# Two-layer mixer with mLSTM, retention and attention branches plus gated feed-forward

A Trainium2 kernel in Tile, and a series of changes to it. Each change is traced through the code, then its result is given.

The kernel runs two layers over six token tiles (four latent, two context); each layer feeds mLSTM, retention and attention branches, merges them, and ends in a convolutional gated feed-forward part. Projections are matmuls on the high and low F32R halves `xh`/`xl` into `psg` tiles, and they are evacuated by VectorE or ScalarE into SBUF or through `stg` tiles into DRAM tiles such as `dr_v`. `Mixer.run` drives a foreground generator and steps background generators (`finish`, `mlstm`, `retention`, `attention`), so the code order of instructions follows the names in `M.done`. TensorE keeps that code order under `manual_schedule`; the other engines are scheduled by tracked dependencies and by slot release. The residual `X` and the mLSTM operands `xin` share one slot of tag `X`, so layer 1 cannot write `xin` until `finish` of layer 0 has read the residual for the last time.

## The inputs

The reference program's inputs, by name, type and shape:

~~~text
x: float32 [1, 512, 1024]
c: float32 [1, 1024]
ctx: float32 [1, 256, 1024]
c_ctx: float32 [1024]
w_mod: float32 [2, 1024, 6144]
b_mod: float32 [2, 6144]
w_in: float32 [2, 1024, 6928]
b_in: float32 [2, 6928]
ret_decay_logit: float32 [2, 2, 4]
ret_gn_g: float32 [2, 512]
attn_qn_g: float32 [2, 64]
attn_kn_g: float32 [2, 64]
mlstm_gn_g: float32 [2, 512]
w_br_ret: float32 [2, 512, 1024]
w_br_att: float32 [2, 512, 1024]
w_br_mlstm: float32 [2, 512, 1024]
w_out: float32 [2, 1024, 1024]
ln1_g: float32 [2, 1024]
ln1_b: float32 [2, 1024]
w_up: float32 [2, 1024, 5632]
conv_w: float32 [2, 3, 5632]
conv_b: float32 [2, 5632]
w_down: float32 [2, 2816, 1024]
ln2_g: float32 [2, 1024]
ln2_b: float32 [2, 1024]
~~~

## The kernel

This version passes the check below. Parts that the changes do not touch are left out, as marked.

~~~python
import contextlib
import functools
import numpy as np
import concourse.bass as bass
import concourse.tile as tile
from concourse import mybir
F32 = mybir.dt.float32
F32R = mybir.dt.float32r
BF = mybir.dt.bfloat16
AF = mybir.ActivationFunctionType
OP = mybir.AluOpType
PSUM = bass.MemoryType.PSUM
DRAM = bass.MemoryType.DRAM
TCKW = dict(schedule_with_timeline_sim=True)
D = 1024
DEPTH = 2
SEQ = 512
CTX = 256
GRID_W = 64
D_FF = 2816
NF = D_FF // 128
EPS = 1e-6
ALPHA = (2.0 * DEPTH) ** 0.25
GROUPS = (5, 5, 6, 6)
GOFF = (0, 5, 10, 16)
O_QR, O_KR, O_VR, O_PR = 0, 256, 512, 1024
O_QA, O_KA, O_VA = 1536, 2048, 2176
O_QM, O_KM, O_VM, O_PM = 2304, 2560, 2816, 3328
O_LI, O_LF, O_G = 3840, 3848, 3856
FM_COLS = ([O_QM, O_QM + 128, O_KM, O_KM + 128] + [O_PM + 128 * i for i in range(4)]
           + [O_QR, O_QR + 128, O_KR, O_KR + 128] + [O_PR + 128 * i for i in range(4)]
           + [O_G + 128 * i for i in range(24)])
B_GL, B_QM, B_KM, B_PM, B_QR, B_KR, B_PR, B_G = 0, 1, 3, 5, 9, 11, 13, 17
TM_COLS = [O_VM, O_VM + 256, O_VR, O_VR + 256, O_QA, O_QA + 256, O_KA]
C_ID, C_DF, C_DB, C_TF, C_TB, C_PF, C_PB = [128 * i for i in range(7)]
C_SEL = 7 * 128
C_MF, C_MB = C_SEL + 512, C_SEL + 640
C_RF = C_MB + 128
C_COS = C_RF + 1024
C_SIN = C_COS + 256
C_POS = C_SIN + 256
C_ND = C_POS + 2
C_SM = C_ND + 4
C_END = C_SM + 2
# ... lines 45 to 83 left out
def layout(inputs):
    f = {k: np.asarray(v) for k, v in inputs.items()}
    A = {}
# ... lines 87 to 131 left out
def bc(ap, dim, n):
    shape = list(ap.shape)
    shape.insert(dim, n)
    return ap.unsqueeze(dim).to_broadcast(shape)
class Mixer:
    def __init__(self):
        self.t = 0.0
        self.bg = []
        self.done = set()
    def cost(self, us):
        self.t += us
    def add(self, gen, need=()):
        self.bg.append([gen, set(need), 0.0])
# ... lines 145 to 165 left out
    def run(self, fg):
        for need in fg:
            while self.step_bg(False):
                pass
            if need:
                while need not in self.done:
                    assert self.step_bg(True), need
        while self.bg:
            assert self.step_bg(True)
def program(nc, tc, I, OUT):
    from contextlib import ExitStack
    with ExitStack() as es:
        es.enter_context(tc.manual_schedule(engines={mybir.EngineType.PE}))
        _program(es, nc, tc, I, OUT)
def _program(es, nc, tc, I, OUT):
    V, S, G, SP = nc.vector, nc.scalar, nc.gpsimd, nc.sync
    M = Mixer()
    def mm(out, lhsT, rhs, **kw):
        n = 1
        for d in out.shape[1:]:
            n *= d
        r = {F32: 1.7, BF: 0.43}.get(rhs.dtype, 0.425 if n >= 256 else 1.7)
        M.cost(n * r / 1e3)
        nc.tensor.matmul(out, lhsT, rhs, **kw)
    def tr(out, in_):
        M.cost(0.107)
        nc.tensor.transpose(out, in_, ident)
    cst = es.enter_context(tc.tile_pool(name="cst", bufs=1))
    wp = es.enter_context(tc.tile_pool(name="wp", bufs=2))
    xp = es.enter_context(tc.tile_pool(name="xp", bufs=1))
    sp = es.enter_context(tc.tile_pool(name="sp", bufs=1))
    psg = es.enter_context(tc.tile_pool(name="psg", bufs=3, space=PSUM))
    psp = es.enter_context(tc.tile_pool(name="psp", bufs=5, space=PSUM))
    dr = es.enter_context(tc.tile_pool(name="dr", bufs=1, space=DRAM))
    def St(name="s", dt=F32):
        return sp.tile([128, 774], dt, name=name, tag="S", bufs=16)
    def Ht(name="h", dt=F32):
        return sp.tile([128, 512], dt, name=name, tag="H", bufs=12)
    def Xt(name="xres"):
        return sp.tile([128, 6192], F32, name=name, tag="X", bufs=1)
    def stg(name="stg"):
        return wp.tile([128, 768], F32, name=name, tag="stg", bufs=3)
    def small(n, name="sm"):
        return sp.tile([128, 24], F32, name=name, tag="small", bufs=19)[:, :n]
    def pt(name="p"):
        return psp.tile([128, 512], F32, name=name, tag="p")
    def gt(name="g"):
        return psg.tile([128, 512], F32, name=name, tag="g")
    def ctile(shape, name, dt=F32, bufs=1):
        return cst.tile(shape, dt, name=name, tag=name, bufs=bufs)
# ... lines 216 to 253 left out
    dr_x = dr.tile([6, 128, D], F32, name="dr_x")
    dr_g = dr.tile([24, 128, 768], F32, name="dr_g")
    dr_p = [dr.tile([128, 6, 4, 128], F32, name=f"dr_p{i}") for i in range(2)]
    dr_y = [dr.tile([128, 6, 4, 128], F32, name=f"dr_y{i}") for i in range(3)]
    dr_q = [dr.tile([128, 768], F32, name=f"dr_q{i}") for i in range(4)]
    dr_v = [dr.tile([128, 6, 128], F32, name=f"dr_v{i}") for i in range(4)]
    dr_a = dr.tile([6, 128, 768], F32, name="dr_a")
    def wload(src, n=1024):
        raw = wp.tile([128, 1024], F32, name="raw", tag="raw", bufs=5)
        with tc.high_priority():
            SP.dma_start(out=raw[:, :n], in_=src)
        return raw
    def wblock(src, n=1024):
        raw = wload(src, n)
        h = wp.tile([128, 1024], F32R, name="wh", tag="wh", bufs=2)
        l = wp.tile([128, 1024], F32R, name="wl", tag="wl", bufs=2)
        with tc.high_priority():
            S.copy(h[:, :n], raw[:, :n])
            V.tensor_tensor(l[:, :n], raw[:, :n], h[:, :n].bitcast(F32), op=OP.subtract)
        return h, l
    mod_tail = []
    def flush_mod():
        while mod_tail:
            l, idx, q, part = mod_tail.pop(0)
            pm = pt("pm")
            for i in range(2):
                mm(pm[:, 2 * i:2 * i + 2], part[:, 128 * i:128 * i + 128], selm, start=True, stop=True)
            V.scalar_tensor_tensor(modc[l][:, idx, 2 * q:2 * q + 2], pm[:, :4].rearrange("p (k s) -> p k s", s=2),
                                   1.0 if idx in (1, 4) else 0.0,
                                   bc(bmodT[l][:, 8 * idx + 2 * q:8 * idx + 2 * q + 2], 2, 2), op0=OP.add, op1=OP.add)
    def mod_unit(l, idx, q):
# ... lines 285 to 291 left out
        part = wp.tile([128, 256], F32, name="part", tag="part", bufs=2)
# ... lines 293 to 295 left out
    def tmod(l, idx, n=1):
        for _ in range(n):
            if modq and modq[0][:2] <= (l, idx):
                mod_unit(*modq.pop(0))
    def need_mod(l, idx):
        while modq and modq[0][:2] <= (l, idx):
            mod_unit(*modq.pop(0))
        if any(e[:2] <= (l, idx) for e in mod_tail):
            flush_mod()
    def gate_rows(rows, l, idx, nstream, key):
        need_mod(l, idx)
        pend = []
# ... lines 308 to 316 left out
        for r, dg in pend:
# ... lines 318 to 322 left out
            yield 1
        M.done.add(key)
    def bc_rows(src):
        r = []
        for hf in range(2):
            t = Ht("lnrow")
            SP.dma_start(out=t, in_=src[512 * hf:512 * hf + 512].unsqueeze(0).to_broadcast([128, 512]))
            r.append(t)
        return r
    def rstd_of(var, n, scale=1.0):
        t = small(n, "veps")
        V.tensor_scalar(t, var, scale, EPS, op0=OP.mult, op1=OP.add)
        r = small(n, "rstd")
        G.tensor_tensor(r, t, mhalf[:, :n], op=OP.pow)
        return r
    def stats(pieces):
        st = small(6 * len(pieces), "bst")
        for i, a in enumerate(pieces):
            V.bn_stats(st[:, 6 * i:6 * i + 6], a)
        mv = small(2, "mv")
        V.bn_aggr(mv, st)
        return mv, rstd_of(mv[:, 1:2], 1)
# ... lines 345 to 363 left out
    def new_xT():
        return (xp.tile([128, 8, 768], F32R, name="xh", tag="xh"), xp.tile([128, 8, 768], F32R, name="xl", tag="xl"))
    def fm(blk, xh, xl, segs, evac, nk=8, kb=0, co=0, w=128):
        h, l = blk
        n = nk * 3
        for a, b in segs:
            g = gt()
            i = 0
            for wt, xts in ((h, (xh, xl)), (l, (xh,))):
                for k in range(nk):
                    for xt in xts:
                        mm(g[:, :b - a], wt[:, k * w + co:k * w + co + 128], xt[:, kb + k, a:b], start=(i == 0), stop=(i == n - 1))
                        i += 1
                    if i % 6 == 0:
                        yield
            evac(g[:, :b - a], a, b)
# ... lines 380 to 403 left out
    def x_lhs(xh, xl):
        return lambda k, t, lo: (xl if lo else xh)[:, k, 128 * t:128 * t + 128]
    def evac_bias(out, g, bcol, scale=1.0):
        S.activation(out, g, AF.Identity, bias=bcol, scale=scale)
# ... lines 408 to 420 left out
    def readout(yn, br, c):
        gch = Ht("gch")
        SP.dma_start(out=gch, in_=dr_p[br][:, c].rearrange("p f t -> p (f t)"))
        p = pt("pyt")
        for h in range(4):
            tr(p[:, 128 * h:128 * h + 128], yn[:, 128 * h:128 * h + 128])
        V.tensor_tensor(gch, p, gch, op=OP.mult)
        SP.dma_start(out=dr_y[br][:, c].rearrange("p f t -> p (f t)"), in_=gch)
# ... lines 429 to 479 left out
    def scores(km, qm, c):
        ps = [pt("pSe"), pt("pSo")]
        for h in range(4):
            j, r0 = h // 2, 64 * (h % 2)
            mm(ps[h % 2][:, 128 * j:128 * j + 128], km[j][r0:r0 + 64, 128 * c:128 * c + 128],
               qm[j][r0:r0 + 64, 128 * c:128 * c + 128], start=True, stop=True)
        return ps
    def mlstm_rows(gl, bfm):
        li, xx, aa, bb, ea, mm_ = St("li"), St("xx"), St("aa"), St("bb"), St("ea"), St("mm")
        for g, a, b in gl:
            evac_bias(li[0:36, a:b], g[0:36], bfm[0:36, B_GL:B_GL + 1])
            evac_bias(xx[0:36, a:b], g[64:100], bfm[64:100, B_GL:B_GL + 1])
        return li, xx, aa, bb, ea, mm_
    def mlstm(l, tiles, qm, km, vm, chunks, nq):
# ... lines 494 to 553 left out
        C = []
# ... lines 555 to 571 left out
        def expo(c):
            for d in range(2):
                V.tensor_tensor(rf[64 + 32 * d:68 + 32 * d, d].rearrange("p (h t) -> p h t", h=4),
                                bc(mx[32 * d:32 * d + 4, 128 * c:128 * c + 128], 1, 4), bc(nd[32 * d:32 * d + 4], 2, 128),
                                op=OP.mult)
# ... lines 577 to 662 left out
    def retention(l, chunks, nq):
        qt, mask, kt, cd = ret_tables(l)
        qr, kr, vr = [], [], []
        for i in range(2):
            t = St("kr")
            SP.dma_start(out=t[:, :768], in_=dr_q[2 + i])
            kr.append(t)
        for i in range(4):
            t = St("vr")
            SP.dma_start(out=t[:, :768], in_=dr_v[i].rearrange("p c e -> p (c e)"))
            vr.append(t)
        for i in range(2):
            t = St("qr")
            SP.dma_start(out=t[:, :nq], in_=dr_q[i][:, :nq])
            qr.append(t)
        yield 11
        C = []
        yield from states(C, kr, vr, 128, lambda c, d: kt[:, d], lambda h, c: cd[:, h:h + 1])
        qd = []
        nch = nq // 128
        for h in range(4):
            j, r0 = h // 2, 64 * (h % 2)
            q = St("qdr")
            for d in range(2):
                V.tensor_tensor(q[64 * d:64 * d + 64, :nq].rearrange("p (c t) -> p c t", c=nch),
                                qr[j][r0:r0 + 64, :nq].rearrange("p (c t) -> p c t", c=nch),
                                bc(qt[r0:r0 + 64, d, j], 1, nch), op=OP.mult)
            qd.append(q)
        def stage_a(c):
            ps = scores(kr, qr, c)
            P_ = Ht("Pr")
            P4 = P_.rearrange("p (j i t) -> p j i t", j=2, i=2)
            m4 = mask.rearrange("p (j i) t -> p j i t", i=2)
            for i in range(2):
                V.tensor_tensor(P4[:, :, i, :], ps[i][:, :256].rearrange("p (j t) -> p j t", j=2), m4[:, :, i, :],
                                op=OP.mult)
            return P_
        def stage_b(c, P_):
            cs = slice(128 * c, 128 * c + 128)
            po = pt("pO")
            for h in range(4):
                j, i = divmod(h, 2)
                mm(po[:, 128 * h:128 * h + 128], P_[:, 128 * h:128 * h + 128], vr[h][:, 128 * c:128 * c + 128],
                   start=True, stop=False)
                mm(po[:, 128 * h:128 * h + 128], qd[h][:, cs], C[j][c // 3][:, c % 3, i, :], start=False, stop=True)
            return head_norm(po.rearrange("p (h e) -> p h e", h=4))
        yield 6
        P_ = stage_a(chunks[0])
        prev = None
        for i, c in enumerate(chunks):
            yield 2.0
            Pn = stage_a(chunks[i + 1]) if i + 1 < len(chunks) else None
            if prev:
                readout(prev[0], 1, prev[1])
            prev = (stage_b(c, P_), c)
            P_ = Pn
        yield 4.5
        readout(prev[0], 1, prev[1])
        M.done.add(f"r{l}")
# ... lines 722 to 738 left out
    def attention(l, qtiles, ydir):
        g, Cg, Sg = rope_tables(l)
        Vt = St("va")
        KH = [St("KH", F32R) for _ in range(2)]
        KL = [St("KL", F32R) for _ in range(2)]
# ... lines 744 to 773 left out
        def whole(gen):
            try:
                while True:
                    next(gen)
            except StopIteration as e:
                return e.value
# ... lines 780 to 800 left out
        def prep(t):
            return normed(t, 0, 8, 0)
        def stack(qn):
# ... lines 804 to 806 left out
            Q = [Ht("Qe", F32R), Ht("Qo", F32R)]
# ... lines 808 to 843 left out
        def flip(pe, segs):
            PT = St("PT")
            for a, b in segs:
                pq = pt("pPT")
                for kk in range((b - a) // 128):
                    tr(pq[:, 128 * kk:128 * kk + 128], pe[:, a + 128 * kk:a + 128 * kk + 128])
                S.copy(PT[:, a:b], pq[:, :b - a])
            return PT
        def av(po, PTs, j, k0):
            for kt in range(k0, 6):
                for i in range(2):
                    gi = (2 * j + i) // 4
                    mm(po[64 * i:64 * i + 64, 128 * j:128 * j + 128],
                       Vt[:, 128 * kt + 64 * gi:128 * kt + 64 * gi + 64], PTs[i][:, 128 * kt:128 * kt + 128],
                       start=(kt == k0), stop=(kt == 5))
            M.cost(-0.1 * (6 - k0))
# ... lines 860 to 862 left out
        Q = {qtiles[0]: stack(qn)}
# ... lines 864 to 903 left out
    def brow(l, i):
        t = wp.tile([128, 256], F32, name="brow", tag="brow", bufs=1)
        SP.dma_start(out=t, in_=I["btm"][l, i].unsqueeze(0).to_broadcast([128, 256]))
        return t
    def xsrc(l, t):
        if l == 0:
            return I["x"][128 * t:128 * t + 128] if t < 4 else I["ctx"][128 * (t - 4):128 * (t - 4) + 128]
        return dr_x[t]
    def start_x(xh, xl):
        order = (4, 5, 0, 1, 2, 3)
        xts = {}
        def load(t):
            xt = xts[t] = [Ht("xt"), Ht("xt")]
            src = xsrc(0, t)
            for hf in range(2):
                SP.dma_start(out=xt[hf], in_=src[:, 512 * hf:512 * hf + 512])
        def norm(t):
            xt = xts[t]
            mv, r = stats(xt)
            nb = small(1, "nb")
            V.scalar_tensor_tensor(nb, mv[:, 0:1], -1.0, r, op0=OP.mult, op1=OP.mult)
            for hf in range(2):
                S.activation(xt[hf], xt[hf], AF.Identity, scale=r, bias=nb)
        for t in order[:5]:
            load(t)
        yield 0
        for t in order[:5]:
            norm(t)
        for hf in range(2):
            if hf:
                yield "mods"
            for t in order:
                to_xT(xts[t], t, xh, xl, modc[0], 0, int(t >= 4), (hf,))
                M.done.add(f"x0.0.{t}.{hf}")
                if not hf and t == 4:
                    load(3)
                    norm(3)
                yield 0 if hf else 0.5
    def finish(key, X, xslot, gname, bname, l, tiles, emit, xT=None, mc=None, sidx=0, mi=None):
        lg, lb = bc_rows(I[gname][l]), bc_rows(I[bname][l])
        prev = None
        def post(t, xn):
            need_mod(*mi[:2])
            tmod(*mi[2:])
            to_xT(xn, t, xT[0], xT[1], mc, sidx, int(t >= 4))
            M.done.add(f"{key}.{t}")
        for t in tiles:
            yield f"{key}.acc{t}"
            if prev:
                post(*prev)
                prev = None
            pc = [X[:, xslot(t), 512 * hf:512 * hf + 512] for hf in range(2)]
            mv = small(2, "mv")
            V.bn_aggr(mv, bst[:, t])
            r = rstd_of(mv[:, 1:2], 1)
            sm = small(4, "lnsum")
            for hf in range(2):
                V.scalar_tensor_tensor(pc[hf], pc[hf], mv[:, 0:1], lg[hf], op0=OP.subtract, op1=OP.mult)
                V.scalar_tensor_tensor(pc[hf], pc[hf], r, lb[hf], op0=OP.mult, op1=OP.add, accum_out=sm[:, hf:hf + 1])
                if emit:
                    emit(t, hf)
            if xT is None:
                continue
            nb, nm = small(1, "nb"), small(1, "nm")
            V.tensor_scalar(nm, sm[:, 0:1], sm[:, 1:2], -1.0 / 32768, op0=OP.add, op1=OP.mult)
            xn = [Ht("xn"), Ht("xn")]
            for hf in range(2):
                S.activation(xn[hf], pc[hf], AF.Square, scale=1.0 / 32, bias=nm, accum_out=sm[:, 2 + hf:3 + hf])
            ve, r = small(1, "veps"), small(1, "rstd")
            V.scalar_tensor_tensor(ve, sm[:, 2:3], EPS, sm[:, 3:4], op0=OP.add, op1=OP.add)
            G.tensor_tensor(r, ve, mhalf[:, :1], op=OP.pow)
            V.scalar_tensor_tensor(nb, nm, 32.0, r, op0=OP.mult, op1=OP.mult)
            for hf in range(2):
                S.activation(xn[hf], pc[hf], AF.Identity, scale=r, bias=nb)
            prev = (t, xn)
            yield 9.0
        if prev:
            post(*prev)
        M.done.add(f"{key}.end")
    def accumulate(l, X, xslot, ts, g, q, rows, first, final):
        hf, co = divmod(q, 2)
        i = 0
        while i < len(ts):
            n = 1
            while i + n < len(ts) and (ts[i + n] >= 4) == (ts[i] >= 4):
                n += 1
            t = ts[i]
            tmp = stg()
            t3 = tmp[:, :256 * n].rearrange("p (t c) -> p t c", c=256)
            V.tensor_tensor(t3, g[:, i:i + n], bc(rows[int(t >= 4)][hf][:, 256 * co:256 * co + 256], 1, n), op=OP.mult)
            xs = X[:, xslot(t):xslot(t) + n, 256 * q:256 * q + 256]
            V.scalar_tensor_tensor(xs, xs, ALPHA if first else 1.0, t3, op0=OP.mult, op1=OP.add)
            if final:
                for u in range(t, t + n):
                    V.bn_stats(bst[:, u, 6 * q:6 * q + 6], X[:, xslot(u), 256 * q:256 * q + 256])
            i += n
    LAT, ALL = ((0, 512),), ((0, 512), (512, 768))
    def layer(l, xT, key):
        last = l == DEPTH - 1
        nq = 512 if last else 768
        qseg = LAT if last else ALL
        nqt = nq // 128
        chunks = tuple(range(nqt))
        xh, xl = xT
        bfm = ctile([128, 41], "bfm", bufs=2)
        SP.dma_start(out=bfm, in_=I["bfm"][l])
        bq = ctile([128, 41], "bq", bufs=2)
        V.tensor_scalar(bq, bfm, 0.125, None, op0=OP.mult)
        bh = ctile([128, 41], "bh", bufs=2)
        V.tensor_scalar(bh, bfm, 0.5, None, op0=OP.mult)
        gn = ctile([128, 8], "gn", bufs=2)
        SP.dma_start(out=gn, in_=I["gnT"][l])
        gnh = ctile([128, 8], "gnh", bufs=2)
        V.tensor_scalar(gnh, gn, 0.5, None, op0=OP.mult)
        conv = ctile([128, 2 * NF, 4], "conv")
        SP.dma_start(out=conv.rearrange("p a b -> p (a b)"), in_=I["convT"][l])
        def tm_in(i, evac, tiles, hook=None):
            b = brow(l, i)
            yield from tm([I["wtm"][l, i, 0], I["wtm"][l, i, 1]], x_lhs(xh, xl), tiles, (4, 4), lambda ts, g: evac(ts, g, b), hook)
        xin = Xt("xin")
        vm = [xin[:, 774 * h:774 * h + 774] for h in range(4)]
        km_ = [xin[:, 3096 + 768 * i:3864 + 768 * i] for i in range(2)]
        qm_ = [xin[:, 4632 + 768 * i:5400 + 768 * i] for i in range(2)]
        for h in range(4):
            G.memset(vm[h].rearrange("p (c e) -> p c e", c=6)[:, :, 128:129], 1.0)
        def ev_vm(i):
            def ev(ts, g, b):
                for hh in range(2):
                    V.tensor_tensor(vm[2 * i + hh].rearrange("p (c e) -> p c e", c=6)[:, ts[0]:ts[0] + len(ts), 0:128],
                                    g[:, :, 128 * hh:128 * hh + 128], bc(b[:, 128 * hh:128 * hh + 128], 1, len(ts)), op=OP.add)
            return ev
        glt = St("glt")
        G.memset(glt[:, :768], 0.0)
        def tm_vmg(tiles):
            b = brow(l, 1)
            put = ev_vm(1)
            def ev(ts, g):
                put(ts, g[:, :, 0:256], b)
                V.tensor_copy(glt[:, 128 * ts[0]:128 * ts[0] + 128].rearrange("p (a e) -> p a e", a=4)[:, :, 0:4],
                              g[:, 0, 256:272].rearrange("p (a e) -> p a e", a=4))
            cuts = (0, 816, 1632, 2176)
            yield from tm([I["wvg"][l][:, a:b] for a, b in zip(cuts, cuts[1:])], x_lhs(xh, xl), tiles, (3, 3, 2), ev, w=272)
        def ev_vr(i):
            def ev(ts, g, b):
                t = stg()
                n = len(ts)
                t3 = t[:, :256 * n].rearrange("p (t c) -> p t c", c=256)
                V.tensor_tensor(t3, g, bc(b, 1, n), op=OP.add)
                for hh in range(2):
                    SP.dma_start(out=dr_v[2 * i + hh][:, ts[0]:ts[0] + n], in_=t3[:, :, 128 * hh:128 * hh + 128])
            return ev
        def ev_a(i):
            def ev(ts, g, b):
                t = stg()
                n = len(ts)
                t3 = t[:, :256 * n].rearrange("p (t c) -> p t c", c=256)
                V.tensor_tensor(t3, g, bc(b, 1, n), op=OP.add)
                c0 = (0, 256, 512)[i]
                for ti in range(n):
                    SP.dma_start(out=dr_a[ts[ti]][:, c0:c0 + 256], in_=t3[:, ti])
            return ev
        def first_tiles(hf, ts):
            if not hf and ts[0] == 4:
                mod_unit(0, 1, 2)
            for t in ts:
                yield f"{key}.{t}.{hf}"
            if not hf and ts[0] == 4:
                mod_unit(0, 0, 2)
            if not hf and ts[0] == 2:
                mod_unit(0, 0, 3)
                flush_mod()
                M.done.add("mods")
            if not hf and ts[0] == 0:
                mod_unit(0, 1, 3)
        if l == 0:
            yield from tm_in(0, ev_vm(0), (4, 5, 0, 1, 2, 3), first_tiles)
            for ts in ((4, 5, 0), (1, 2, 3)):
                yield from tm_vmg(ts)
        else:
            for t in (4, 5):
                yield f"{key}.{t}"
            for i in range(2):
                yield from tm_in(2 + i, ev_vr(i), (4, 5))
            for t in (0, 1):
                yield f"{key}.{t}"
            for i in range(2):
                yield from tm_in(2 + i, ev_vr(i), (0, 1))
            for t in (2, 3):
                yield f"{key}.{t}"
            yield from tm_in(0, ev_vm(0), (4, 5, 0, 1, 2, 3))
            for ts in ((4, 5, 0), (1, 2, 3)):
                yield from tm_vmg(ts)
        qm, km = [], []
        for i in range(2):
            t = km_[i]
            km.append(t)
            if i:
                gl = []
                for a, b in ALL:
                    p = pt("pgl")
                    for c in range(a, b, 128):
                        tr(p[:, c - a:c - a + 128], glt[:, c:c + 128])
                    gl.append((p[:, :b - a], a, b))
                M.add(mlstm(l, mlstm_rows(gl, bfm), qm, km, vm, chunks, nq))
            yield from fm(wblock(I["wfm"][l, B_KM - 1 + i]), xh, xl, ALL,
                          lambda g, a, b: evac_bias(t[:, a:b], g, bq[:, B_KM + i:B_KM + i + 1], scale=0.125))
        for i in range(2):
            t = qm_[i]
            qm.append(t)
            yield from fm(wblock(I["wfm"][l, B_QM - 1 + i]), xh, xl, qseg,
                          lambda g, a, b: evac_bias(t[:, a:b], g, bfm[:, B_QM + i:B_QM + i + 1]))
        M.done.add("vm")
        def p_gate(br, f):
            col = (B_PM if br == 0 else B_PR) + f
            def ev(g, a, b):
                t = stg()
                n = b - a
                S.activation(t[:, :n], g, AF.Tanh, scale=0.5, bias=bh[:, col:col + 1])
                if br == 0:
                    V.tensor_scalar(t[:, :n], t[:, :n], 1.0, gnh[:, f:f + 1], op0=OP.add, op1=OP.mult)
                else:
                    u = stg()
                    V.tensor_scalar(u[:, :n], g, bfm[:, col:col + 1], gnh[:, 4 + f:5 + f], op0=OP.add, op1=OP.mult)
                    V.scalar_tensor_tensor(t[:, :n], t[:, :n], 1.0, u[:, :n], op0=OP.add, op1=OP.mult)
                SP.dma_start(out=dr_p[br][:, a // 128:b // 128, f, :], in_=t[:, :n].rearrange("p (c t) -> p c t", t=128))
            yield from fm(wblock(I["wfm"][l, col - 1]), xh, xl, qseg, ev)
        for f in range(4):
            yield from p_gate(0, f)
            tmod(0, 4)
        M.done.add("pm")
        for i in range(2):
            def ev(g, a, b):
                t = stg()
                evac_bias(t[:, :b - a], g, bq[:, B_KR + i:B_KR + i + 1], scale=0.125)
                SP.dma_start(out=dr_q[2 + i][:, a:b], in_=t[:, :b - a])
            yield from fm(wblock(I["wfm"][l, B_KR - 1 + i]), xh, xl, ALL, ev)
            tmod(0, 4)
        for i in range(2):
            def ev(g, a, b):
                t = stg()
                evac_bias(t[:, :b - a], g, bfm[:, B_QR + i:B_QR + i + 1])
                SP.dma_start(out=dr_q[i][:, a:b], in_=t[:, :b - a])
            yield from fm(wblock(I["wfm"][l, B_QR - 1 + i]), xh, xl, qseg, ev)
            tmod(0, 4)
        for i in range(2):
            yield from tm_in(2 + i, ev_vr(i), (2, 3) if l else (0, 1, 2, 3, 4, 5))
        for f in range(4):
            yield from p_gate(1, f)
        M.add(retention(l, chunks, nq), [f"m{l}"])
        yield from tm_in(6, ev_a(2), (0, 1, 2, 3, 4, 5))
        for i in (0, 1):
            yield from tm_in(4 + i, ev_a(i), tuple(range(nqt)))
        M.done.add("qa")
        ydir = []
        M.add(attention(l, chunks, ydir), [f"r{l}"])
        for f in range(24):
            def ev(g, a, b):
                t = stg()
                S.activation(t[:, :b - a], g, AF.Tanh, scale=0.5, bias=bh[:, B_G + f:B_G + f + 1])
                SP.dma_start(out=dr_g[f][:, a:b], in_=t[:, :b - a])
            yield from fm(wblock(I["wfm"][l, B_G - 1 + f]), xh, xl, qseg, ev)
        yh, yl = new_xT()
        def yprep(bi):
            for k in range(4):
                t = stg()
                kk = 4 * (bi % 2) + k
                SP.dma_start(out=t[:, :nq].rearrange("p (c t) -> p c t", t=128), in_=dr_y[bi][:, :nqt, k, :])
                S.copy(yh[:, kk, :nq], t[:, :nq])
                V.tensor_tensor(yl[:, kk, :nq], t[:, :nq], yh[:, kk, :nq].bitcast(F32), op=OP.subtract)
        def yatt(t, y):
            c = slice(128 * t, 128 * t + 128)
            y3 = y.rearrange("p (f t) -> p f t", f=4)
            S.copy(yh[:, 0:4, c], y3)
            V.tensor_tensor(yl[:, 0:4, c], y3, yh[:, 0:4, c].bitcast(F32), op=OP.subtract)
        def yatt_load(t):
            y = stg()[:, :512]
            SP.dma_start(out=y, in_=dr_y[2][:, t].rearrange("p f t -> p (f t)"))
            yatt(t, y)
        zt = None
        zh, zl = [None] * 8, [None] * 8
        def zv(f, a, b):
            if not last:
                return zt[:, 768 * f + a:768 * f + b]
            if b - a == 256:
                o = 8 * a + 256 * f
                return zt[:, o:o + 256]
            return zt[:, :4096].rearrange("p (s f c) -> p f s c", s=2, f=8)[:, f]
        def split(x):
            return x.rearrange("p (s c) -> p s c", c=256) if last and x.shape[1] == 512 else x
        def merge(bi, segs):
            nonlocal zt
            gi0 = (16, 0, 8)[bi]
            lo, hi = segs[0][0], segs[-1][1]
            for q in range(4):
                blk = wblock(I["wbr"][l, bi, q])
                if bi == 0 and q == 1:
                    yprep(1)
                if bi == 1 and yold:
                    yatt_load(yold.pop(0))
                    if yold:
                        yatt_load(yold.pop(0))
                for i in range(2):
                    f = 2 * q + i
                    gs = stg()
                    SP.dma_start(out=gs[:, lo:hi], in_=dr_g[gi0 + f][:, lo:hi])
                    if zt is None:
                        zt = Xt("z")
                    def ev(g, a, b):
                        z = zv(f, a, b)
                        if bi == 0:
                            V.scalar_tensor_tensor(z, split(gs[:, a:b]), 1.0, split(g), op0=OP.add, op1=OP.mult)
                        else:
                            V.scalar_tensor_tensor(gs[:, a:b], gs[:, a:b], 1.0, g, op0=OP.add, op1=OP.mult)
                            V.tensor_tensor(z, z, split(gs[:, a:b]), op=OP.add)
                    yield from fm(blk, yh, yl, segs, ev, nk=4, kb=4 * (bi % 2), co=128 * i, w=256)
                    if bi == 2:
                        if last:
                            zh[f], zl[f] = yh[:, f, 512:768], yl[:, f, 512:768]
                        else:
                            zh[f], zl[f] = St("zh", F32R)[:, :768], St("zl", F32R)[:, :768]
                        z = zv(f, lo, hi)
                        S.activation(zh[f], z, AF.Copy, scale=0.5)
                        V.scalar_tensor_tensor(zl[f], z, 0.5, zh[f].bitcast(F32), op0=OP.mult, op1=OP.subtract)
        trips = ((0, 1), (2, 3)) if last else ((4, 5, 0), (1, 2, 3))
        aparts = trips if last else (chunks,)
        asegs = ((0, 256), (256, 512)) if last else ((0, 768),)
        xslot = (lambda t: t + 2 if t > 1 else t) if last else (lambda t: t)
        key = f"f{l}"
        lt = (0, 1, 2, 3) if last else (4, 5, 0, 1, 2, 3)
        hT = None
        X = None
        rows = []
        yold = []
        yield f"r{l}"
        yprep(0)
        tmod(0, 4, 4)
        yield from merge(0, qseg)
        ydir.append(yatt)
        yold.extend(t for t in chunks if f"a{l}.{t}" in M.done)
        yield from merge(1, qseg)
        assert not yold
        M.add(gate_rows(rows, l, 2, 1 if last else 2, f"g2{l}"))
        for pi, ats in enumerate(aparts):
            yield f"a{l}.{ats[-1]}"
            yield from merge(2, (asegs[pi],) if last else qseg)
            tlo = asegs[pi][0] if last else 0
            z_lhs = lambda k, t, lo: (zl if lo else zh)[k][:, 128 * t - tlo:128 * t - tlo + 128]
            if pi == 0:
                X = (zt if last else Xt())[:, :6144].rearrange("p (t c) -> p t c", t=6)
                yield f"g2{l}"
                hT = (yh, yl) if last else new_xT()
                M.add(finish(key, X, xslot, "ln1_g", "ln1_b", l, lt, None, hT, modc[l], 3, (l, 4, 1, 5, 1) if last else (0, 4, 1, 1, 2)), [f"a{l}"])
            for ts in ((ats,) if last else trips):
                for t in ts:
                    SP.dma_start(out=X[:, xslot(t)], in_=xsrc(l, t))
            for ts in ((ats,) if last else trips):
                for q in range(4):
                    yield from tm([I["wout"][l, q, 0], I["wout"][l, q, 1]], z_lhs, ts, (4, 4),
                                  lambda tt, g: accumulate(l, X, xslot, tt, g, q, rows, True, True))
                M.done.update(f"{key}.acc{t}" for t in ts)
        hh, hl = hT
        key2 = f"x{l + 1}"
        def conv3(jj, t, g, a, b, edge):
            S.activation(t[:, a:b], g, AF.Identity, bias=conv[:, jj, 3:4], scale=conv[:, jj, 1:2])
            V.scalar_tensor_tensor(t[:, a + 1:b], g[:, :b - a - 1], conv[:, jj, 0:1], t[:, a + 1:b], op0=OP.mult, op1=OP.add)
            V.scalar_tensor_tensor(t[:, a:b - 1], g[:, 1:b - a], conv[:, jj, 2:3], t[:, a:b - 1], op0=OP.mult, op1=OP.add)
            if edge is not None and a == 0:
                V.tensor_copy(edge[:, 0:1], t[:, b - 1:b])
                V.tensor_copy(edge[:, 1:2], g[:, b - 1:b])
            if edge is not None and a > 0:
                V.scalar_tensor_tensor(t[:, a - 1:a], g[:, 0:1], conv[:, jj, 2:3], edge[:, 0:1], op0=OP.mult, op1=OP.add)
                V.scalar_tensor_tensor(t[:, a:a + 1], edge[:, 1:2], conv[:, jj, 0:1], t[:, a:a + 1], op0=OP.mult, op1=OP.add)
        edges = ctile([128, 2, GROUPS[0], 2], "edges") if last else None
        for gr, (go, gnum) in enumerate(zip(GOFF, GROUPS)):
            ah, al = [], []
            passes = [qseg]
            if gr == 0:
                passes = [((0, 256),), ((256, 512),)] if last else [((512, 768),), LAT]
            for pi, segs in enumerate(passes):
                if gr == 0:
                    for t in range(segs[0][0] // 128, segs[0][1] // 128):
                        yield f"{key}.{t}"
                for jn, j in enumerate(range(go, go + gnum)):
                    tt = []
                    lo, hi = segs[0][0], segs[-1][1]
                    cut = gr == 0 and last
                    for half, jj in enumerate((j, NF + j)):
                        t = stg("tc")
                        edge = edges[:, half, jn] if cut else None
                        yield from fm(wblock(I["wup"][l, jj]), hh, hl, segs,
                                      lambda g, a, b: conv3(jj, t, g, a, b, edge))
                        tt.append(t)
                        if gr and not last:
                            tmod(1, 1)
                    if cut:
                        lo, hi = (0, 255) if pi == 0 else (255, 512)
                    S.activation(tt[1][:, lo:hi], tt[1][:, lo:hi], AF.Silu)
                    V.tensor_tensor(tt[0][:, lo:hi], tt[0][:, lo:hi], tt[1][:, lo:hi], op=OP.mult)
                    if pi == 0:
                        ah.append(St("ah", F32R))
                        al.append(St("al", F32R))
                    ahi = S.copy(ah[jn][:, lo:hi], tt[0][:, lo:hi])
                    ali = V.tensor_tensor(al[jn][:, lo:hi], tt[0][:, lo:hi], ah[jn][:, lo:hi].bitcast(F32), op=OP.subtract)
                    if gr == 0 and pi == len(passes) - 1 and jn == gnum - 2:
                        rows = []
                        M.add(gate_rows(rows, l, 5, 1 if last else 2, f"g5{l}"))
            alh = lambda k, t, lo: (al if lo else ah)[k][:, 128 * t:128 * t + 128]
            final = gr == len(GROUPS) - 1
            if final:
                if last:
                    def emit(t, hf):
                        c = slice(512 * hf, 512 * hf + 512)
                        SP.dma_start(out=OUT[128 * t:128 * t + 128, c], in_=X[:, xslot(t), c])
                    M.add(finish(key2, X, xslot, "ln2_g", "ln2_b", l, lt, emit))
                else:
                    def emit(t, hf):
                        if hf:
                            SP.dma_start(out=dr_x[t], in_=X[:, xslot(t)])
                    nx = new_xT()
                    M.add(finish(key2, X, xslot, "ln2_g", "ln2_b", l, lt, emit, nx, modc[l + 1], 0, (1, 1, 1, 4, 2)))
            if gr == 0:
                yield f"g5{l}"
            kept = {}
            def keep(q, si, src):
                if (q, si) not in kept:
                    if len(kept) < 2:
                        kept[q, si] = wblock(src, src.shape[1])
                    else:
                        n = src.shape[1]
                        o = 1536 * q + 1024 * si
                        raw = wload(src, n)
                        h, m = (x.rearrange("p a b -> p (a b)")[:, o:o + n] for x in (hh, hl))
                        with tc.issue_after(ahi.ins):
                            S.copy(h, raw[:, :n])
                        with tc.issue_after(ali.ins):
                            V.tensor_tensor(m, raw[:, :n], h.bitcast(F32), op=OP.subtract)
                        kept[q, si] = h, m
                return kept[q, si]
            for ts in (((0, 1), (2,), (3,)) if final and last else trips if final else (tuple(range(nqt)),)):
                for q in range(4):
                    n0 = gnum - 2
                    srcs = [I["wdn"][l, q][:, go:go + n0].rearrange("p k c -> p (k c)"),
                            I["wdn"][l, q][:, go + n0:go + gnum].rearrange("p k c -> p (k c)")]
                    if final and last:
                        srcs = [functools.partial(keep, q, si, src) for si, src in enumerate(srcs)]
                    yield from tm(srcs, alh, ts, (n0, 2), lambda tt, g: accumulate(l, X, xslot, tt, g, q, rows, gr == 0, final))
                if final:
                    M.done.update(f"{key2}.acc{t}" for t in ts)
        if not last:
            M.done -= {"vm", "pm", "qa"}
            yield from layer(l + 1, nx, key2)
    def top():
        xT = new_xT()
        sx = start_x(*xT)
        next(sx)
        for q in range(2):
            for i in (1, 0):
                mod_unit(0, i, q)
        flush_mod()
        M.add(sx)
        late_consts()
        yield from layer(0, xT, "x0.0")
    M.run(top())
def kernel(**inputs):
    import concourse.bacc as _bacc
    from concourse.bass_utils import run_bass_kernel_spmd as _run
    A = layout(inputs)
    nc = _bacc.Bacc("TRN2", target_bir_lowering=False, num_devices=1)
    I = {k: nc.dram_tensor(f"in_{k}_dram", a.shape, mybir.dt.from_np(a.dtype), kind="ExternalInput").ap() for k, a in A.items()}
    out = nc.dram_tensor("out_0_dram", (1, SEQ, D), F32, kind="ExternalOutput").ap()
    with tile.TileContext(nc, **TCKW) as tc:
        program(nc, tc, I, out[0])
    r = _run(nc, [{f"in_{k}_dram": a for k, a in A.items()}], core_ids=[0])
    return r.results[0]["out_0_dram"]
~~~

## The check

Each version is built for the chip and then run in the instruction-level simulator with its race detector on. The run must end, and the outputs must be finite and agree with the reference within bounds. A version can fail by a data race (a PSUM bank conflict among them), a semaphore race, a deadlock, NaN or inf, wrong values, a read of memory that it has not written, or a refusal by the build. The simulator fills memory that was never written with NaN and refuses most reads of bytes that still belong to an earlier tile. Tile gives a tile its slot at its first write; tiles of one tag take their slots in the order in which the code first writes them, while other ready work may be reordered; a deadlock over slots is found when the kernel is built.

## Change 1, to the kernel above

~~~diff
--- before.py
+++ after.py
@@ -1146,7 +1146,7 @@
             yield from fm(wblock(I["wfm"][l, B_QR - 1 + i]), xh, xl, qseg, ev)
             tmod(0, 4)
         for i in range(2):
-            yield from tm_in(2 + i, ev_vr(i), (2, 3) if l else (0, 1, 2, 3, 4, 5))
+            yield from tm_in(2 + i, ev_vr(i), (0, 1, 2, 3) if l else (0, 1, 2, 3, 4, 5))
         for f in range(4):
             yield from p_gate(1, f)
         M.add(retention(l, chunks, nq), [f"m{l}"])
~~~

In the second layer, the late value projection of the retention branch now runs over token tiles 0 to 3 instead of 2 and 3, so tiles 0 and 1 are projected a second time. Two things are to be checked: whether both writes of tiles 0 and 1 into `dr_v` land before `retention` loads them, and whether `xh` and `xl` still hold those tiles at the late `tm_in`.

`ev_vr` puts the biased projection into a `stg` tile and sends it by `SP.dma_start(out=dr_v[2 * i + hh][:, ts[0]:ts[0] + n], ...)`. For tiles 0 and 1 of layer 1 this runs twice, from the same weights, bias row, `xh` and `xl`, so both writes carry equal values. `dr_v` holds tiles of pool `dr`, so overlapping accesses are tracked. `M.add(retention(l, chunks, nq), [f"m{l}"])` follows the late loop, and a generator's body runs only when stepped, so the loads are traced after both writes. They wait on the writes' completion semaphores, the only order between DMAs that the Trainium skill (DMA: Bandwidth & Descriptors) grants. The layer writes 4, 5 early, 0, 1 twice and 2, 3 late.

`xh` and `xl` have one slot each in `xp`. All six `x1` marks are awaited before `ev_vm`. The next `new_xT()` is `yh, yl = new_xT()`, below the late `tm_in`, and its first write waits until the late matmuls have read the old pair. The late evacuation reads the bias row and takes a `stg` slot; it never touches `X`.

Verdict: it passes the check.

Result: the version passed the check.

## Change 2, to the kernel above

~~~diff
--- before.py
+++ after.py
@@ -1080,18 +1080,10 @@
             for ts in ((4, 5, 0), (1, 2, 3)):
                 yield from tm_vmg(ts)
         else:
-            for t in (4, 5):
-                yield f"{key}.{t}"
-            for i in range(2):
-                yield from tm_in(2 + i, ev_vr(i), (4, 5))
-            for t in (0, 1):
-                yield f"{key}.{t}"
-            for i in range(2):
-                yield from tm_in(2 + i, ev_vr(i), (0, 1))
-            for t in (2, 3):
-                yield f"{key}.{t}"
-            yield from tm_in(0, ev_vm(0), (4, 5, 0, 1, 2, 3))
-            for ts in ((4, 5, 0), (1, 2, 3)):
+            for ts in ((4, 5), (0, 1), (2, 3)):
+                for t in ts:
+                    yield f"{key}.{t}"
+                yield from tm_in(0, ev_vm(0), ts)
                 yield from tm_vmg(ts)
         qm, km = [], []
         for i in range(2):
@@ -1229,7 +1221,7 @@
         asegs = ((0, 256), (256, 512)) if last else ((0, 768),)
         xslot = (lambda t: t + 2 if t > 1 else t) if last else (lambda t: t)
         key = f"f{l}"
-        lt = (0, 1, 2, 3) if last else (4, 5, 0, 1, 2, 3)
+        lt = (0, 1, 2, 3) if last else (4, 5, 3, 0, 1, 2)
         hT = None
         X = None
         rows = []
~~~

The second layer's early `ev_vr` projections give way to `tm_in(0, ev_vm(0), ts)` and `tm_vmg(ts)` on tile pairs, and the first layer's `lt` puts tile 3 third. Two things are to be checked: whether all six tiles of `dr_v` receive this layer's values before `retention` reads them, and whether `finish`, following `lt`, can release `X` while the pairs hold `psg` slots.

`dr_v` is made once in `_program`, four DRAM tiles of shape `[128, 6, 128]`, and both layers use it. Layer 0 fills all six token tiles. In layer 1 the early `ev_vr` calls on (4, 5) and (0, 1) are gone, and the late call passes `(2, 3) if l else (0, 1, 2, 3, 4, 5)`. This layer therefore writes two of six tiles, yet `retention` loads the whole of `dr_v[i]`, 768 columns. Tiles 0, 1, 4 and 5 still hold layer 0's values: the memory is written and ordered, so neither NaN nor a race appears.

The pair (4, 5) takes one `psg` slot for `tm_in` (2 × 256 = 512) and two for `tm_vmg` (2 × 272 exceeds a bank). With `lt` ending in 2, `x1.1` is set in tile 2's turn, and that turn runs on to `yield 9.0`, past the last read of `X`. Those reads are traced before any fourth `g`, so `X` is released.

The build completes, and `stage_b` multiplies `vr[h][:, 128 * c:128 * c + 128]` for chunks 0 and 1 with the first layer's values. The output is wrong.

Verdict: it gives wrong values.

Result: the version gave wrong values.

~~~text
output 0 (1, 512, 1024): relative error 6.394e-01 (under 2e-2 is asked for); farthest at (0, 1, 90): 5.394753456115723 for -4.291970729827881
~~~

## Change 3, on top of change 1

~~~diff
--- before.py
+++ after.py
@@ -1084,11 +1084,7 @@
                 yield f"{key}.{t}"
             for i in range(2):
                 yield from tm_in(2 + i, ev_vr(i), (4, 5))
-            for t in (0, 1):
-                yield f"{key}.{t}"
-            for i in range(2):
-                yield from tm_in(2 + i, ev_vr(i), (0, 1))
-            for t in (2, 3):
+            for t in (0, 1, 2, 3):
                 yield f"{key}.{t}"
             yield from tm_in(0, ev_vm(0), (4, 5, 0, 1, 2, 3))
             for ts in ((4, 5, 0), (1, 2, 3)):
~~~

The second layer drops the early `ev_vr` projection of tiles 0 and 1 and waits for tiles 0 to 3 together before the `ev_vm` projection. Two things are to be checked: whether the early and late `ev_vr` calls together write every tile of `dr_v` that `retention` loads, and whether `finish` can mark all four tiles done with no foreground matmuls issued between them.

In layer 1 the early loop still runs `ev_vr(i)` on `(4, 5)`, for `i` 0 and 1. The late call in the version it starts from passes `(0, 1, 2, 3)` when `l` is 1. Each `i` writes two heads, so all four `dr_v` tiles receive 2 + 4 = 6 token tiles, each written once. `M.add(retention(l, chunks, nq), [f"m{l}"])` stands below the late loop, so its loads are traced after these writes and tracked against them.

At `yield f"{key}.{t}"` the mixer repeats `assert self.step_bg(True), need` until the mark exists. `finish` waits only for `x1.acc` marks, and the down projection of layer 0 set all six before layer 1 began. Its other yields are plain costs. Its `H` demand is four `lnrow` tiles plus, per turn, two `xn` tiles and the two `mod` tiles of `to_xT`, against 12 slots. Each turn calls `post(*prev)` before it makes new `xn` tiles, so the transposes that free the old pair are already in TensorE's order. Tile 3 is marked by the `post` after the loop. No foreground matmul is needed, and `ev_vm` starts with every read of the old `X` already traced.

Verdict: it passes the check.

Result: the version passed the check.

## Change 4, to the kernel above

~~~diff
--- before.py
+++ after.py
@@ -1229,7 +1229,7 @@
         asegs = ((0, 256), (256, 512)) if last else ((0, 768),)
         xslot = (lambda t: t + 2 if t > 1 else t) if last else (lambda t: t)
         key = f"f{l}"
-        lt = (0, 1, 2, 3) if last else (4, 5, 0, 1, 2, 3)
+        lt = (0, 1, 2, 3) if last else (4, 5, 3, 0, 1, 2)
         hT = None
         X = None
         rows = []
~~~

The first layer's `lt`, which sets the order in which both `finish` passes take the token tiles, moves tile 3 ahead of tiles 0, 1 and 2. Two things are to be checked: whether each `acc` mark that `finish` waits for is set by `trips` before the foreground needs a later tile, and whether the `H` tiles for `xn` can recycle in the new order.

In layer 0 `trips` stays `((4, 5, 0), (1, 2, 3))`, and `M.done.update(f"{key}.acc{t}" for t in ts)` runs after each trip. `finish` now asks for `acc4`, `acc5`, then `acc3`, so it parks until the second trip ends, and `post` for tile 5 comes after that. The foreground first asks for `f0.4` and `f0.5` in the `gr == 0` pass, below both trip loops, when all six marks exist. In the second `finish` the same holds for `x1.4`, which is first asked for inside layer 1, after the last trip. Layer 1 awaits `x1.2`, now the final post, before `ev_vm`, so all reads of the old `X` are already traced.

`H` has 12 slots. `finish` holds four `lnrow` tiles, and each turn emits `post(*prev)` before it makes the next two `xn` tiles. While parked it keeps only tile 5's pair unposted. The second trip's `accumulate` takes `stg`, `X` and `bst`, no new `H` tile, so that pair cannot stop it. The count per turn does not depend on which tile the turn handles.

Verdict: it passes the check.

Result: the version passed the check.

## Change 5, on top of change 3

~~~diff
--- before.py
+++ after.py
@@ -1080,14 +1080,10 @@
             for ts in ((4, 5, 0), (1, 2, 3)):
                 yield from tm_vmg(ts)
         else:
-            for t in (4, 5):
-                yield f"{key}.{t}"
-            for i in range(2):
-                yield from tm_in(2 + i, ev_vr(i), (4, 5))
-            for t in (0, 1, 2, 3):
-                yield f"{key}.{t}"
-            yield from tm_in(0, ev_vm(0), (4, 5, 0, 1, 2, 3))
-            for ts in ((4, 5, 0), (1, 2, 3)):
+            for ts in ((4, 5), (0, 1), (2, 3)):
+                for t in ts:
+                    yield f"{key}.{t}"
+                yield from tm_in(0, ev_vm(0), ts)
                 yield from tm_vmg(ts)
         qm, km = [], []
         for i in range(2):
@@ -1142,7 +1138,7 @@
             yield from fm(wblock(I["wfm"][l, B_QR - 1 + i]), xh, xl, qseg, ev)
             tmod(0, 4)
         for i in range(2):
-            yield from tm_in(2 + i, ev_vr(i), (0, 1, 2, 3) if l else (0, 1, 2, 3, 4, 5))
+            yield from tm_in(2 + i, ev_vr(i), (0, 1, 2, 3, 4, 5))
         for f in range(4):
             yield from p_gate(1, f)
         M.add(retention(l, chunks, nq), [f"m{l}"])
@@ -1220,12 +1216,12 @@
                         z = zv(f, lo, hi)
                         S.activation(zh[f], z, AF.Copy, scale=0.5)
                         V.scalar_tensor_tensor(zl[f], z, 0.5, zh[f].bitcast(F32), op0=OP.mult, op1=OP.subtract)
-        trips = ((0, 1), (2, 3)) if last else ((4, 5, 0), (1, 2, 3))
+        trips = ((0, 1), (2, 3)) if last else ((3, 4, 5), (0, 1, 2))
         aparts = trips if last else (chunks,)
         asegs = ((0, 256), (256, 512)) if last else ((0, 768),)
         xslot = (lambda t: t + 2 if t > 1 else t) if last else (lambda t: t)
         key = f"f{l}"
-        lt = (0, 1, 2, 3) if last else (4, 5, 0, 1, 2, 3)
+        lt = (0, 1, 2, 3) if last else (4, 5, 3, 0, 1, 2)
         hT = None
         X = None
         rows = []
~~~

The second layer runs `ev_vm` and `tm_vmg` on tile pairs as they arrive and all of `ev_vr` late, while the first layer's `trips` and `lt` are regrouped around tile 3. Two things are to be checked: whether `ev_vm` can wait for the `X` slot, which `finish` releases, while the pairs hold `psg` slots, and whether `accumulate` handles the mixed group `(3, 4, 5)` with the right `rows`.

For (4, 5), `tm_in` fills one `psg` tile (2 × 256 = 512) and `tm_vmg` two, since 2 × 272 exceeds a bank. These three slots stay full while `ev_vm` waits for `X`. TensorE keeps code order, so a fourth `g` must come after all the TensorE work that the release of `X` depends on. Before it, the foreground awaits `x1.0` and `x1.1`. With `lt` `(4, 5, 3, 0, 1, 2)`, `post` for tile 1 runs in tile 2's turn, and from that `post` the turn next returns control at `yield 9.0`, after the last read of `X`. The transposes of 4, 5, 3, 0 and 1 stand ahead of the fourth `g` too. `X` is released, `xin` is written and the three slots drain.

`accumulate` extends `n` only while `(ts[i + n] >= 4) == (ts[i] >= 4)`. Tile 3 goes alone with `rows[0]`; 4 and 5 take `rows[1]`, each at its own slot of `X`. `(0, 1, 2)` uses `rows[0]` throughout. The trips set `acc3` to `acc5`, then `acc0` to `acc2`, which covers `lt` in order. The late `ev_vr` writes all six tiles of `dr_v` before `M.add(retention(...))`.

Verdict: it passes the check.

Result: the version passed the check.
